# A change to a kernel

A Trainium2 kernel in raw Bass. Each change is traced through the code before it is run; then its result is given, and at the end why.

## The inputs

From the reference program:

~~~python
D_MODEL = 2048
BATCH = 1
SEQ = 256
DEPTH = 1
DEC_BATCH = 8
DEC_SEQ = 4
PAST_LEN = 256
PAGE_SIZE = 128
D_MIX = D_MODEL
CONV_CH = D_MIX // 2
CONV_W = 31
N_HEADS = 8
HEAD_DIM = (D_MIX - CONV_CH) // N_HEADS
ATT_W = N_HEADS * HEAD_DIM
ROT_DIM = HEAD_DIM // 4
ROPE_THETA = 500000.0
WINDOWS = (128, 512, 2048)
DILATIONS = (1, 4, 16)
Q_BLOCK = 128
WIN_MAX = max(WINDOWS)
ATT_SCALE = HEAD_DIM ** -0.5
IN_COLS = 2 * CONV_CH + 3 * ATT_W
N_ADA = 6
PEER_HEADS = 8
PEER_NKEYS = 128
PEER_DK = 128
PEER_TOPK = 16
N_EXPERTS = PEER_NKEYS * PEER_NKEYS
TOK_BLOCK = 128
EPS = 1e-6
kernel_name = 'hymba_conformer_dilated_peer_decode_step'
_drawn_inputs = setup_inputs
def setup_inputs(seed: int = 0) -> dict:
    key = jax.random.key(seed)
    ks = jax.random.split(key, 24)
    def nrm(k, shape, scale):
        return jax.random.normal(k, shape, jnp.float32) * scale
    lw = min(WIN_MAX, PAST_LEN)
    return {
        'x_prompt': nrm(ks[0], (BATCH, SEQ, D_MODEL), 1.0),
        'x_sample': nrm(ks[1], (DEC_BATCH, DEC_SEQ, D_MODEL), 1.0),
        'cache_k': nrm(ks[2], (DEPTH, DEC_BATCH, lw, N_HEADS, HEAD_DIM), 1.0),
        'cache_v': nrm(ks[3], (DEPTH, DEC_BATCH, lw, N_HEADS, HEAD_DIM), 1.0),
        'state_conv': nrm(ks[4], (DEPTH, DEC_BATCH, CONV_W - 1, CONV_CH), 0.5),
        'c_prompt': nrm(ks[5], (BATCH, D_MODEL), 1.0),
        'c_sample': nrm(ks[6], (DEC_BATCH, D_MODEL), 1.0),
        'w_ada': nrm(ks[7], (DEPTH, D_MODEL, N_ADA * D_MODEL), 0.1 * D_MODEL ** -0.5),
        'b_ada': nrm(ks[8], (DEPTH, N_ADA * D_MODEL), 0.01),
        'norm1_g': 1.0 + nrm(ks[9], (DEPTH, D_MODEL), 0.02),
        'w_in': nrm(ks[10], (DEPTH, D_MODEL, IN_COLS), D_MODEL ** -0.5),
        'conv_w': nrm(ks[11], (DEPTH, CONV_W, CONV_CH), CONV_W ** -0.5),
        'conv_b': nrm(ks[12], (DEPTH, CONV_CH), 0.01),
        'conv_ln_g': 1.0 + nrm(ks[13], (DEPTH, CONV_CH), 0.02),
        'conv_ln_b': nrm(ks[14], (DEPTH, CONV_CH), 0.01),
        'attn_out_g': 1.0 + nrm(ks[15], (DEPTH, N_HEADS, HEAD_DIM), 0.02),
        'w_out': nrm(ks[16], (DEPTH, D_MIX, D_MODEL), D_MIX ** -0.5),
        'norm2_g': 1.0 + nrm(ks[17], (DEPTH, D_MODEL), 0.02),
        'peer_wq': nrm(ks[18], (DEPTH, D_MODEL, PEER_HEADS * 2 * PEER_DK), D_MODEL ** -0.5),
        'peer_keys': nrm(ks[19], (DEPTH, PEER_HEADS, 2, PEER_NKEYS, PEER_DK), PEER_DK ** -0.5),
        'peer_u': nrm(ks[20], (DEPTH, N_EXPERTS, D_MODEL), D_MODEL ** -0.5),
        'peer_v': nrm(ks[21], (DEPTH, N_EXPERTS, D_MODEL), PEER_HEADS ** -0.5),
        'final_g': 1.0 + nrm(ks[22], (D_MODEL,), 0.02),
    }
def setup_inputs(seed=0):
    import zlib
    import numpy as np
    out = dict(_drawn_inputs(seed))
    spreads = {}
    factors = {'conv_b': 3.907,
     'conv_ln_g': 25.892,
     'conv_ln_b': 52.957,
     'final_g': 22.194,
     'attn_out_g': 18.397,
     'norm2_g': 14.639}
    for name, (base, spread) in spreads.items():
        noise = np.random.default_rng([zlib.crc32(name.encode()), seed]).standard_normal(out[name].shape)
        drawn = base * np.exp(spread * noise) if base else spread * noise
        out[name] = jnp.asarray(drawn.astype(out[name].dtype))
    for name, factor in factors.items():
        out[name] = (out[name] * factor).astype(out[name].dtype)
    return out
~~~

## The kernel

This version passes the check below. Parts that the changes do not touch are left out, as marked.

~~~python
from contextlib import ExitStack
import concourse.bass as bass
from concourse import mybir
F32 = mybir.dt.float32
F32R = mybir.dt.float32r
U32 = mybir.dt.uint32
ALU = mybir.AluOpType
ACT = mybir.ActivationFunctionType
AX_X = mybir.AxisListType.X
P = 128
D = 2048
KC = D // P
SEQ = 256
DB, DS = 8, 4
TS = DB * DS
T = SEQ + TS
NC = 1 + DB
PAST = 256
CONV_W = 31
HIST = CONV_W - 1
CT = 8
GW_P = HIST + SEQ
GW_S = HIST + DS
GW = GW_P + DB * GW_S
H = 8
E = 128
ROT = 32
SCALE = float(E) ** -0.5
EPS = 1e-6
N_ADA = 6
TOPK = 16
NK = 128
HALF = NK // 2
NEG = -3.0e38
UNIT = 1024
TOK_TILES = ((0, 128), (128, 128), (256, 32))
ADA_TILES = N_ADA * D // 512
ADA_FIRST = 8
ADA_MIXER = 12
Q_GLU = 2 * ADA_FIRST
Q_QKV = Q_GLU + CT
Q_ADA_MIXER = Q_QKV + 12
Q_OUT = Q_ADA_MIXER + 2 * ADA_MIXER
Q_ADA_LAST = Q_OUT + KC // 2
Q_WQ = Q_ADA_LAST + 2 * (ADA_TILES - ADA_FIRST - ADA_MIXER)
Q_PEER = Q_WQ + KC // 2
PAIRS = HALF // 2
KV_PAIRS = 3 * H // 2
G_GROUPS = T // 8
JOBS = [(0, 0), (1, 0), (2, 0), (3, 0), (0, 1), (4, 0), (5, 0), (6, 0), (7, 0), (1, 1)]
ADA_BESIDE = (1, 1, 1, 2, 1, 1, 1, 1, 2, 1)
JOB_COLS = (((0, 128, 0), (128, 384, 1)), ((0, 288, 0),))
V_G1, V_G2, V_GF = 0, 16, 32
V_LNG, V_LNB, V_CB, V_AG = 48, 56, 64, 72
V_CW = 80
V_ADA = V_CW + CT * CONV_W
V_N = V_ADA + N_ADA * KC
K_ID, K_ONE, K_IOTA, K_SEL, K_IO16 = 0, 128, 256, 384, 394
K_EPS = 410
K_N = 411
M_CP, M_NP, M_CS, M_NS, M_RC, M_RS, M_PERM = 0, 384, 768, 1056, 1344, 1632, 1920
M_N = M_PERM + P
def layer_kernel(nc, xT_d, cT_d, glu0_d, w_ada_d, w_in_d, w_out_d, w_q_d, keys_d, u_d, v_d, ck_d, cv_d,
                 vecs_d, consts_d, masks_d, y_d, k_out, v_out, convp_out, convs_out):
    spill_d = nc.dram_tensor("x1_spill", [P, KC * T], F32).ap()
    base = [16512]
    def at(name, shape, dt, offset):
        return nc.alloc_sbuf_tensor_at(name, shape, dt, offset=offset)
    def sb(name, shape, dt=F32):
        n = 4
        for s in shape[1:]:
            n *= s
        t = at(name, shape, dt, base[0])
        base[0] += (n + 63) // 64 * 64
        return t
    raw = [sb(f"raw{s}", [P, UNIT]) for s in range(4)]
    hi = [sb(f"hi{s}", [P, UNIT], F32R) for s in range(4)]
    lo = [sb(f"lo{s}", [P, UNIT], F32R) for s in range(4)]
# ... lines 79 to 81 left out
    x_at = base[0]
# ... lines 83 to 86 left out
    consts = sb("consts", [P, K_N])
# ... lines 88 to 97 left out
    zone = base[0]
# ... lines 99 to 135 left out
    G = at("G", [P, T, HALF], F32, zone)
    w_hi = [at(f"w_hi{b}", [P, 2, T], F32R, zone + 73728 + 2304 * b) for b in range(2)]
    w_lo = [at(f"w_lo{b}", [P, 2, T], F32R, zone + 78336 + 2304 * b) for b in range(2)]
    w_f = at("w_f", [P, 2, T], F32, zone + 82944)
    gl = [at(f"gl{b}", [P, 2, T], F32, zone + 85248 + 2304 * b) for b in range(2)]
    one1 = [at(f"one1_{b}", [P, 8, NK], F32, zone + 73728 + 4096 * b) for b in range(2)]
    one2 = [at(f"one2_{b}", [P, 8, HALF], F32, zone + 81920 + 2048 * b) for b in range(2)]
    i1T = at("i1T", [P, T], F32, mods_at)
    i2T = at("i2T", [P, T], F32, mods_at + 4 * T)
    gT = at("gT", [P, T], F32, mods_at + 8 * T)
    acc = at("acc", [P, KC, T], F32, x_at)
    x2 = at("x2", [P, KC, T], F32, zone)
    fin = at("fin", [P, KC, T], F32, zone + 18432)
    assert zone + 89856 <= nc.sbuf_usable_end
    ident, ones = consts[:, K_ID:K_ID + P], consts[:, K_ONE:K_ONE + P]
    iota = consts[:, K_IOTA:K_IOTA + NK]
    with ExitStack() as ctx:
        def sem(name):
            return ctx.enter_context(nc.semaphore(name))
        zb = ctx.enter_context(nc.psum_tensor("zb", [P, 4, 512], F32))
        vb = ctx.enter_context(nc.psum_tensor("vb", [P, 4, 512], F32))
# ... lines 157 to 159 left out
        lo_ready = sem("lo_ready")
        unit_used = sem("unit_used")
# ... lines 162 to 179 left out
        h_split = sem("h_split")
# ... lines 181 to 227 left out
        picks_copied = sem("picks_copied")
        spilled = sem("spilled")
        one_ready = sem("one_ready")
        g_ready = sem("g_ready")
        g_copied = sem("g_copied")
        acc_zero = sem("acc_zero")
        gelu_done = sem("gelu_done")
        w_mid = sem("w_mid")
        w_ready = sem("w_ready")
        vb_ready = sem("vb_ready")
        vb_free = sem("vb_free")
# ... lines 239 to 243 left out
        block = ctx.enter_context(nc.Block())
        def over(ap, n):
            return ap.unsqueeze(1).to_broadcast([ap.shape[0], n, ap.shape[1]])
        def per_token(ap, n, width):
            return ap.to_broadcast([P, n, width])
        def load(sp, q, s, dst_src):
            sp.wait_ge(lo_ready, 4 * q + s + 1)
            sp.dma_start(raw[s][:, :] if dst_src[0] is None else dst_src[0], dst_src[1]).then_inc(raw_in[s], 16)
        def split_hi(act, q, s):
            act.wait_ge(raw_in[s], 16 * q + 16)
            act.wait_ge(unit_used, 4 * q + s + 1)
            act.activation(hi[s][:, :], raw[s][:, :], ACT.Copy).then_inc(hi_ready, 1)
        def split_lo(dve, q, s):
            dve.wait_ge(hi_ready, 4 * q + s + 1)
            dve.tensor_tensor(lo[s][:, :], raw[s][:, :], hi[s][:, :].bitcast(F32), ALU.subtract) \
                .then_inc(lo_ready, 1)
        def project(pe, q, parity, tile=None):
            for s in range(4):
                bank = 2 * parity + s // 2
                if s % 2 == 0 and tile is not None:
                    pe.wait_ge(z_free, tile + s // 2 + 1)
                pe.wait_ge(lo_ready, 4 * q + s + 5)
                for j in range(8):
                    k = 8 * (s % 2) + j
                    w_h, w_l = hi[s][:, j * P:(j + 1) * P], lo[s][:, j * P:(j + 1) * P]
                    pe.matmul(zb[:, bank, 0:T], w_h, act_hi[:, k, :], start=(k == 0), stop=False)
                    pe.matmul(zb[:, bank, 0:T], w_h, act_lo[:, k, :], start=False, stop=False)
                    last = pe.matmul(zb[:, bank, 0:T], w_l, act_hi[:, k, :], start=False, stop=(k == KC - 1))
                last.then_inc(unit_used, 1)
        @block.sync
        def _(sp):
            def load_ada(q0, n0, count):
                with sp.Fori(0, count) as n:
                    for k in range(8):
                        load(sp, q0 + 2 * n + k // 4, k % 4, (None, w_ada_d[n + n0, k]))
            load_ada(0, 0, ADA_FIRST)
            with sp.Fori(0, CT) as j:
                for s in range(4):
                    load(sp, Q_GLU + j, s, (None, w_in_d[2 * j + s // 2][:, UNIT * (s % 2):UNIT * (s % 2 + 1)]))
            with sp.Fori(0, 12) as j:
                for s in range(4):
                    load(sp, Q_QKV + j, s,
                         (None, w_in_d[2 * CT + 2 * j + s // 2][:, UNIT * (s % 2):UNIT * (s % 2 + 1)]))
            def load_proj(q0, w_d):
                with sp.Fori(0, KC // 2) as j:
                    for s in range(4):
                        load(sp, q0 + j, s, (None, w_d[2 * j + s // 2][:, UNIT * (s % 2):UNIT * (s % 2 + 1)]))
            load_ada(Q_ADA_MIXER, ADA_FIRST, ADA_MIXER)
            load_proj(Q_OUT, w_out_d)
            load_ada(Q_ADA_LAST, ADA_FIRST + ADA_MIXER, ADA_TILES - ADA_FIRST - ADA_MIXER)
            load_proj(Q_WQ, w_q_d)
            def load_u(half, pair, q):
                for s in range(4):
                    i2 = HALF * half + 2 * pair + s // 2
                    load(sp, q, s, (None, u_d[i2][:, UNIT * (s % 2):UNIT * (s % 2 + 1)]))
            def load_v(half, pair, q):
                for s in range(4):
                    dst = raw[s][:, :].rearrange("p (a d) -> p a d", a=2)
                    load(sp, q, s, (dst, v_d[:, bass.ds(HALF * half + 2 * pair, 2), 512 * s:512 * (s + 1)]))
            for half in range(2):
                q0 = Q_PEER + HALF * half
                load_u(half, 0, q0)
                with sp.Fori(0, PAIRS - 1) as i:
                    load_u(half, i + 1, q0 + 2 * i + 1)
                    load_v(half, i, q0 + 2 * i + 2)
                load_v(half, PAIRS - 1, q0 + HALF - 1)
        @block.gpsimd
        def _(pool):
            pool.wait_ge(vecs_in, 16)
            pool.wait_ge(mods_ready, ADA_FIRST + 2)
            with pool.Fori(0, CT) as ct:
                pool.wait_ge(glu_ready, ct + 2)
                row = glu[:, bass.ds(ct, 1), GW_P:GW]
                window = bass.AP(row.tensor, row.offset, [list(row.ap[0]), [GW_S, DB], [1, DS], [1, CONV_W]])
                taps = vecs[:, bass.ds(V_CW + CONV_W * ct, CONV_W)]
                taps = bass.AP(taps.tensor, taps.offset, [list(taps.ap[0]), [0, DB], [0, DS], [1, CONV_W]])
                out = prod[:, :, :].rearrange("p (b s) w -> p b s w", b=DB)
                pool.tensor_tensor(out, window, taps, ALU.mult).then_inc(prod_step, 1)
                for k, n in enumerate((16, 8, 4, 2)):
                    pool.wait_ge(prod_step, 5 * ct + k + 1)
                    m = min(n, CONV_W - n)
                    pool.tensor_tensor(prod[:, :, 0:m], prod[:, :, 0:m], prod[:, :, n:n + m], ALU.add) \
                        .then_inc(prod_step, 1)
                pool.wait_ge(prod_step, 5 * ct + 5)
                pool.tensor_tensor(conv_y[:, bass.ds(ct, 1), SEQ:T].rearrange("p c t -> p t c"), prod[:, :, 0:1],
                                   prod[:, :, 1:2], ALU.add).then_inc(conv_s_done, 1)
                pool.wait_ge(conv_s_done, ct + 1)
            pool.dma_start(convp_out, glu[:, :, SEQ:GW_P]).then_inc(hist_out, 16)
            for ct in range(CT):
                src = glu[:, ct, GW_P:GW].rearrange("p (b w) -> p b w", b=DB)[:, :, DS:GW_S]
                pool.dma_start(convs_out[:, ct], src).then_inc(hist_out, 16)
            pool.wait_ge(qkv_evac, KV_PAIRS)
            pool.dma_start(v_out, qkvT[:, 2 * H:3 * H, :]).then_inc(v_out_done, 16)
            pool.wait_ge(rope_done, 5)
            pool.dma_start(k_out, qkvT[:, H:2 * H, :]).then_inc(k_out_done, 16)
            pool.wait_ge(prob_ready, len(JOBS))
            pool.dma_start(keysT[:, :, :], keys_d).then_inc(keys_in, 16)
            pool.wait_ge(h_split, 3)
            pool.dma_start(spill_d, xT[:, :, :].rearrange("p k t -> p (k t)")).then_inc(spilled, 16)
            pool.wait_ge(w_ready, 2 * PAIRS + 2)
            pool.dma_start(x2[:, :, :].rearrange("p k t -> p (k t)"), spill_d).then_inc(x1_in, 16)
            for k in range(4):
                pool.wait_ge(y_ready, k + 1)
                pool.dma_start(y_d[:, 4 * k:4 * k + 4], fin[:, 4 * k:4 * k + 4, :]).then_inc(y_out, 16)
            pool.wait_ge(v_out_done, 16)
            pool.wait_ge(k_out_done, 16)
            pool.wait_ge(y_out, 16 * 4)
        @block.scalar
        def _(act):
            def quad_hi(q):
                for s in range(4):
                    split_hi(act, q, s)
            eps = consts[:, K_EPS:K_EPS + 1]
            def root(total, n, ready, k):
                act.wait_ge(ready, k)
                act.activation(rs[:, :], total, ACT.Sqrt, bias=eps, scale=1.0 / n).then_inc(root_ready, 1)
            for dst, src, arrived in ((cT[:, :, :], cT_d, c_in), (xT[:, :, :], xT_d, x_in),
                                      (consts[:, :], consts_d, consts_in), (vecs[:, :], vecs_d, vecs_in),
                                      (glu[:, :, :], glu0_d, glu0_in), (masks[:, :], masks_d, masks_in)):
                act.dma_start(dst, src).then_inc(arrived, 16)
            act.sem_inc(z_free, 4)
            act.sem_inc(row_copied, 2)
# ... lines 366 to 374 left out
            def ada_tile(q, n, b):
                quad_hi(q + 1)
                quad_hi(q + 2)
                act.wait_ge(row_turned, n + 1)
                act.activation(ada_row[b][:, :], zb[0:2 * NC, b, :], ACT.Copy).then_inc(row_copied, 1)
# ... lines 380 to 406 left out
            def load_cache(first, last):
                for n in range(first, min(last, 32)):
                    if n >= 4:
                        act.wait_ge(cache_used, n - 3)
                    src = (ck_d, cv_d)[n // 8 % 2][4 * (n // 16) + n % 8 // 2, n % 2]
                    act.dma_start(cache[n % 4][:, :], src).then_inc(cache_in[n % 4], 16)
# ... lines 413 to 485 left out
            def score_copy(tt):
                n = TOK_TILES[tt][1]
                act.wait_ge(s_ready, tt + 1)
                if tt:
                    act.wait_ge(s_read, tt)
                act.activation(s_tm[0:n, :, :].rearrange("p (b k) d -> p b (k d)", b=4), vb[0:n, :, :], ACT.Copy) \
                    .then_inc(s_copied, 1)
            def gate_exp(tt):
                n = TOK_TILES[tt][1]
                act.wait_ge(gate_in, tt + 1)
                act.activation(g_exp[0:n, :, :], g_exp[0:n, :, :], ACT.Exp).then_inc(gate_out, 1)
            score_copy(0)
            for tt, (t0, n) in enumerate(TOK_TILES):
# ... lines 499 to 502 left out
                for c, dst in enumerate((i1T, i2T, gT)):
                    act.activation(dst[:, t0:t0 + n], zb[:, tt, c * P:c * P + n], ACT.Copy) \
                        .then_inc(picks_copied, 1)
            for half in range(2):
                q0, p0 = Q_PEER + HALF * half, PAIRS * half
                with act.Fori(0, T // 16) as i:
                    for b in range(2):
                        g = 2 * i + b
                        act.wait_ge(g_ready, G_GROUPS * half + g + 3)
                        act.activation(G[:, bass.ds(8 * g, 8), :], vb[:, b, :].rearrange("p (t k) -> p t k", t=8),
                                       ACT.Copy).then_inc(g_copied, 1)
                def gelu(pair, b):
                    act.wait_ge(w_ready, p0 + pair + 1)
                    act.activation(gl[b][:, :, :], zb[:, 2 * b:2 * b + 2, 0:T], ACT.Gelu).then_inc(gelu_done, 1)
                def body(i, b):
                    quad_hi(q0 + 2 * i + 2)
                    gelu(i + 1, (b + 1) % 2)
                    quad_hi(q0 + 2 * i + 3)
                quad_hi(q0 + 1)
                gelu(0, 0)
                with act.Fori(0, (PAIRS - 2) // 2) as m:
                    body(2 * m, 0)
                    body(2 * m + 1, 1)
                body(PAIRS - 2, 0)
                if half == 0:
                    quad_hi(q0 + HALF)
# ... lines 529 to 532 left out
        def _(pe):
            pe.sem_inc(unit_used, 4)
            pe.sem_inc(row_turned, 2)
            pe.sem_inc(g_ready, 2)
            def channel_sum(out, src, chunks, done):
                for k in range(chunks):
                    last = pe.matmul(out, ones, src[:, k, :], start=(k == 0), stop=(k == chunks - 1))
                last.then_inc(done, 1)
# ... lines 541 to 545 left out
            def ada_tile(q, n, b):
                pe.wait_ge(row_copied, n + 1)
                for k in range(8):
                    s = k % 4
                    pe.wait_ge(lo_ready, 4 * q + k + 5)
                    for j in range(2):
                        first, final = k == 0 and j == 0, k == 7 and j == 1
# ... lines 553 to 627 left out
            def turn(n):
                sample = JOBS[n][1]
                pe.wait_ge(prob_ready, n + 1)
                if n:
                    pe.wait_ge(pT_ready, n)
                pe.transpose(vb[:, 2, 0:128], ex[n % 2][:, 0:128], ident)
                pe.transpose(vb[:, 2, 128:256], ex[n % 2][:, 128:256], ident)
                if sample:
                    last = pe.transpose(vb[0:TS, 2, 256:384], ex[n % 2][:, 256:288], ident)
                else:
                    last = pe.transpose(vb[:, 2, 256:384], ex[n % 2][:, 256:384], ident)
                last.then_inc(prob_turned, 1)
# ... lines 640 to 698 left out
            def key_scores(tt):
                t0, n = TOK_TILES[tt]
                if tt:
                    pe.wait_ge(s_copied, tt)
                for hp in range(2 * H):
                    last = pe.matmul(vb[0:n, hp // 4, P * (hp % 4):P * (hp % 4) + P], qpT[:, hp, t0:t0 + n],
                                     keysT[:, hp, :], start=True, stop=True)
                last.then_inc(s_ready, 1)
# ... lines 707 to 709 left out
            for tt, (t0, n) in enumerate(TOK_TILES):
# ... lines 711 to 715 left out
                last.then_inc(picks_turned, 1)
            pe.wait_ge(picks_copied, 3 * 3)
            for half in range(2):
                q0, p0 = Q_PEER + HALF * half, PAIRS * half
                if half:
                    pe.wait_ge(vb_free, 16 * PAIRS + 4)
                with pe.Fori(0, T // 16) as i:
                    for b in range(2):
                        g = G_GROUPS * half + 2 * i + b
                        pe.wait_ge(g_copied, g + 1)
                        pe.wait_ge(one_ready, g + 1)
                        for t in range(8):
                            last = pe.matmul(vb[:, b, HALF * t:HALF * t + HALF], one1[b][:, t, :], one2[b][:, t, :],
                                             start=True, stop=True)
                        last.then_inc(g_ready, 1)
                def mix_experts(i, b, q):
                    pe.wait_ge(w_ready, p0 + i + 3)
                    for s in range(4):
                        pe.wait_ge(lo_ready, 4 * q + s + 5)
                        for d in range(4):
                            if d % 2 == 0:
                                pe.wait_ge(vb_free, 16 * (p0 + i) + 4 * s + d + 1)
                            for e in range(2):
                                v_h = hi[s][:, 512 * e + P * d:512 * e + P * d + P]
                                v_l = lo[s][:, 512 * e + P * d:512 * e + P * d + P]
                                pe.matmul(vb[:, d, 0:T], v_h, w_hi[b][:, e, :], start=(e == 0), stop=False)
                                pe.matmul(vb[:, d, 0:T], v_h, w_lo[b][:, e, :], start=False, stop=False)
                                last = pe.matmul(vb[:, d, 0:T], v_l, w_hi[b][:, e, :], start=False, stop=(e == 1))
                            if d == 1:
                                last.then_inc(vb_ready, 1)
                        last.then_inc(unit_used, 1)
                def body(i, b):
                    pe.wait_ge(gelu_done, p0 + i + 2)
                    project(pe, q0 + 2 * i + 1, (b + 1) % 2)
                    mix_experts(i, b, q0 + 2 * i + 2)
                pe.wait_ge(g_copied, G_GROUPS * (half + 1) + 2)
                pe.wait_ge(gelu_done, p0 + 1)
                project(pe, q0, 0)
                with pe.Fori(0, (PAIRS - 2) // 2) as m:
                    body(2 * m, 0)
                    body(2 * m + 1, 1)
                body(PAIRS - 2, 0)
                mix_experts(PAIRS - 1, 1, q0 + HALF - 1)
# ... lines 759 to 761 left out
        def _(dve):
            steps = [0]
            def mark(ins):
                steps[0] += 1
                return ins.then_inc(dve_step, 1)
            def settle():
                dve.wait_ge(dve_step, steps[0])
            def quad_lo(q):
                for s in range(4):
                    split_lo(dve, q, s)
            def inverse_rms(k):
                dve.wait_ge(root_ready, k)
                mark(dve.reciprocal(rs[:, :], rs[:, :]))
                settle()
            def times_rms():
                mark(dve.tensor_tensor(hF[:, :, :], xT[:, :, :], over(rs[:, :], KC), ALU.mult))
                settle()
            def modulate(op, by):
                mark(dve.tensor_tensor(hF[:, :, 0:SEQ], hF[:, :, 0:SEQ], by[:, :, 0:1].to_broadcast([P, KC, SEQ]), op))
                view = hF[:, :, SEQ:T].rearrange("p k (b s) -> p k b s", b=DB)
                return dve.tensor_tensor(view, view, by[:, :, 1:NC].unsqueeze(3).to_broadcast([P, KC, DB, DS]), op)
            def part_lo(k0, k1, src):
                return dve.tensor_tensor(act_lo[:, k0:k1, :], src, act_hi[:, k0:k1, :].bitcast(F32), ALU.subtract)
# ... lines 785 to 801 left out
            def ada_tile(q, n, b):
                quad_lo(q + 1)
                quad_lo(q + 2)
                dve.wait_ge(row_turned, n + 3)
                dve.tensor_tensor(mods[:, bass.ds(4 * n, 4), :],
                                  zb[:, 3, 64 * b:64 * b + 4 * NC].rearrange("p (c r) -> p c r", c=4),
                                  vecs[:, bass.ds(V_ADA + 4 * n, 4)].unsqueeze(2).to_broadcast([P, 4, NC]),
                                  ALU.add).then_inc(mods_ready, 1)
# ... lines 810 to 813 left out
            def mod(i):
                return mods[:, KC * i:KC * i + KC, :]
            def scale_rows(out, i, g):
                mark(dve.scalar_tensor_tensor(out[:, :, :], mod(i), 1.0,
                                              vecs[:, g:g + KC].unsqueeze(2).to_broadcast([P, KC, NC]),
                                              ALU.add, ALU.mult))
            def gate_rows(out, i):
                mark(dve.tensor_scalar(out[:, :, :], mod(i), 1.0, None, ALU.add))
# ... lines 822 to 1038 left out
            dve.wait_ge(spilled, 16)
            dve.memset(acc[:, :, :], 0.0).then_inc(acc_zero, 1)
            dve.wait_ge(acc_zero, 1)
            dve.wait_ge(picks_copied, 3 * 3)
            for half in range(2):
                q0, p0 = Q_PEER + HALF * half, PAIRS * half
                if half:
                    dve.wait_ge(unit_used, 4 * (Q_PEER + HALF) + 4)
                ks = consts[:, K_IOTA + HALF * half:K_IOTA + HALF * (half + 1)]
                with dve.Fori(0, T // 16) as i:
                    for b in range(2):
                        g = 2 * i + b
                        dve.wait_ge(g_ready, G_GROUPS * half + g + 1)
                        for t in range(8):
                            dve.tensor_scalar(one1[b][:, t, :], iota, i1T[:, bass.ds(8 * g + t, 1)],
                                              gT[:, bass.ds(8 * g + t, 1)], ALU.is_equal, ALU.mult)
                        dve.tensor_tensor(one2[b][:, :, :], over(ks, 8),
                                          i2T[:, bass.ds(8 * g, 8)].unsqueeze(2).to_broadcast([P, 8, HALF]),
                                          ALU.is_equal).then_inc(one_ready, 1)
                def weigh(pair, b):
                    k = p0 + pair
                    dve.wait_ge(gelu_done, k + 3)
                    dve.wait_ge(w_ready, k + 2)
                    gates = G[:, :, bass.ds(2 * pair, 2)].rearrange("p t e -> p e t")
                    dve.tensor_tensor(w_f[:, :, :], gl[b][:, :, :], gates, ALU.mult)
                    dve.tensor_tensor(w_hi[b][:, :, :], gl[b][:, :, :], gates, ALU.mult).then_inc(w_mid, 1)
                    dve.wait_ge(w_mid, k + 1)
                    dve.tensor_tensor(w_lo[b][:, :, :], w_f[:, :, :], w_hi[b][:, :, :].bitcast(F32), ALU.subtract) \
                        .then_inc(w_ready, 1)
                def add_sums(pair, q, s, q_next):
                    for d in range(2):
                        if d == 0:
                            dve.wait_ge(vb_ready, 4 * (p0 + pair) + s + 1)
                        else:
                            if s and q_next is not None:
                                split_lo(dve, q_next, s - 1)
                            dve.wait_ge(unit_used, 4 * q + s + 5)
                        out = acc[:, 4 * s + 2 * d:4 * s + 2 * d + 2, :]
                        dve.tensor_tensor(out, out, vb[:, 2 * d:2 * d + 2, 0:T], ALU.add).then_inc(vb_free, 2)
                def body(i, b):
                    weigh(i, b)
                    quad_lo(q0 + 2 * i + 2)
                    for s in range(4):
                        add_sums(i, q0 + 2 * i + 2, s, q0 + 2 * i + 3)
                    split_lo(dve, q0 + 2 * i + 3, 3)
                dve.wait_ge(g_copied, G_GROUPS * (half + 1) + 2)
                quad_lo(q0 + 1)
                with dve.Fori(0, (PAIRS - 2) // 2) as m:
                    body(2 * m, 0)
                    body(2 * m + 1, 1)
                body(PAIRS - 2, 0)
                weigh(PAIRS - 1, 1)
                for s in range(4):
                    add_sums(PAIRS - 1, q0 + HALF - 1, s, q0 + HALF if half == 0 else None)
                if half == 0:
                    split_lo(dve, q0 + HALF, 3)
            dve.wait_ge(x1_in, 16)
            dve.wait_ge(vb_free, 32 * PAIRS + 4)
# ... lines 1097 to 1100 left out
            settle()
            dve.tensor_tensor(x2[:, :, :], x2[:, :, :], acc[:, :, :], ALU.add).then_inc(x2_ready, 1)
            inverse_rms(5)
            for k in range(KC):
# ... lines 1105 to 1108 left out
_OUTS = [("y", (P, KC, T)), ("k", (P, H, T)), ("v", (P, H, T)), ("conv_p", (P, CT, HIST)),
         ("conv_s", (P, CT, DB, HIST))]
def kernel(**a):
# ... lines 1112 to 1115 left out
    def channels(x, *rest):
        return x.reshape(-1, x.shape[-1] // P, P).transpose(2, 1, 0)
    def tiles(w):
        return w.reshape(KC, P, -1, P).transpose(2, 1, 0, 3).reshape(-1, P, KC * P)
# ... lines 1120 to 1130 left out
    for at, v in ((V_G1, a["norm1_g"]), (V_G2, a["norm2_g"]), (V_GF, a["final_g"]), (V_LNG, a["conv_ln_g"]),
                  (V_LNB, a["conv_ln_b"]), (V_CB, a["conv_b"]), (V_AG, a["attn_out_g"]), (V_ADA, a["b_ada"])):
# ... lines 1133 to 1135 left out
    consts = np.zeros((P, K_N), np.float32)
# ... lines 1137 to 1139 left out
    consts[:2 * NC, K_SEL:K_SEL + NC] = np.tile(np.eye(NC), (2, 1))
    consts[:, K_IO16:K_IO16 + TOPK] = np.arange(TOPK)
    consts[:, K_EPS] = EPS
    def patterns(d):
        return sum(((d >= 0) & (d % dil == 0) & (d // dil <= win // dil)).astype(np.float32)
                   for win, dil in ((128, 1), (512, 4), (2048, 16)))
# ... lines 1146 to 1158 left out
    masks[:ROT, M_RC:M_RC + T] = np.tile(np.cos(ang), (2, 1))
# ... lines 1160 to 1172 left out
    args = [nc.dram_tensor(k, v.shape, F32, kind="ExternalInput").ap() for k, v in ins.items()]
    args += [nc.dram_tensor(f"out_{k}", s, F32, kind="ExternalOutput").ap() for k, s in _OUTS]
# ... lines 1175 to 1185 left out
~~~

## The check

Each version is built for the chip and then run in the instruction-level simulator with its race detector on. The run must end, and the outputs must be finite and agree with the reference within bounds. A version can fail by a data race, a semaphore race, a deadlock, NaN or inf, wrong values, a read of memory that it has not written, or a refusal by the build. The simulator fills memory that was never written with NaN and refuses most reads of bytes that still belong to an earlier tile. The race detector takes semaphore waits and drains, with what follows from them, as order. Queue order serves between TensorE's matmuls and transposes, except in the row-tile case below; on another engine it does not order a compute instruction's write after an earlier compute instruction's read, whatever the distance. It also counts as data races, when nothing orders them, two engines on one PSUM bank and 32-partition quadrant, reads included; two matmuls from different row tiles of one tiling mode into one bank and quadrant; and two Pool instructions in which different Q7 cores both read or both write the same 16 partitions, the cores being counted from each operand's start partition. A wait on an engine's compute instruction covers its earlier compute instructions. Most reads of SBUF or PSUM bytes last written under another tensor's name are refused, padding included.

## Change 1, to the kernel above

~~~diff
--- before.py
+++ after.py
@@ -31,6 +31,10 @@
 TOPK = 16
 NK = 128
 HALF = NK // 2
+TB = 32
+TBLKS = T // TB
+CHUNK = 4
+CHUNKS = HALF // CHUNK
 NEG = -3.0e38
 UNIT = 1024
 TOK_TILES = ((0, 128), (128, 128), (256, 32))
@@ -44,7 +48,7 @@
 Q_ADA_LAST = Q_OUT + KC // 2
 Q_WQ = Q_ADA_LAST + 2 * (ADA_TILES - ADA_FIRST - ADA_MIXER)
 Q_PEER = Q_WQ + KC // 2
-PAIRS = HALF // 2
+PAIRS = NK // 2
 KV_PAIRS = 3 * H // 2
 G_GROUPS = T // 8
 JOBS = [(0, 0), (1, 0), (2, 0), (3, 0), (0, 1), (4, 0), (5, 0), (6, 0), (7, 0), (1, 1)]
@@ -63,6 +67,7 @@
 def layer_kernel(nc, xT_d, cT_d, glu0_d, w_ada_d, w_in_d, w_out_d, w_q_d, keys_d, u_d, v_d, ck_d, cv_d,
                  vecs_d, consts_d, masks_d, y_d, k_out, v_out, convp_out, convs_out):
     spill_d = nc.dram_tensor("x1_spill", [P, KC * T], F32).ap()
+    gates_d = nc.dram_tensor("gates_2nd", [TBLKS, P, CHUNKS, CHUNK * TB], F32).ap()
     base = [16512]
     def at(name, shape, dt, offset):
         return nc.alloc_sbuf_tensor_at(name, shape, dt, offset=offset)
@@ -133,13 +138,14 @@
     f_b = at("f_b", [P, H * TOPK], F32, zone + 75776)
     picks = at("picks", [P, 3, H * TOPK], F32, zone + 76288)
     g_exp = at("g_exp", [P, H, TOPK], F32, zone + 77824)
-    G = at("G", [P, T, HALF], F32, zone)
+    G = at("G", [P, CHUNKS, TBLKS, CHUNK, TB], F32, zone)
     w_hi = [at(f"w_hi{b}", [P, 2, T], F32R, zone + 73728 + 2304 * b) for b in range(2)]
     w_lo = [at(f"w_lo{b}", [P, 2, T], F32R, zone + 78336 + 2304 * b) for b in range(2)]
     w_f = at("w_f", [P, 2, T], F32, zone + 82944)
     gl = [at(f"gl{b}", [P, 2, T], F32, zone + 85248 + 2304 * b) for b in range(2)]
     one1 = [at(f"one1_{b}", [P, 8, NK], F32, zone + 73728 + 4096 * b) for b in range(2)]
-    one2 = [at(f"one2_{b}", [P, 8, HALF], F32, zone + 81920 + 2048 * b) for b in range(2)]
+    one2 = [at(f"one2_{b}", [P, 8, NK], F32, zone + 81920 + 4096 * b) for b in range(2)]
+    stage = [at(f"stage{b}", [P, CHUNKS, CHUNK, TB], F32, x_at + 8192 * b) for b in range(2)]
     i1T = at("i1T", [P, T], F32, mods_at)
     i2T = at("i2T", [P, T], F32, mods_at + 4 * T)
     gT = at("gT", [P, T], F32, mods_at + 8 * T)
@@ -230,6 +236,9 @@
         one_ready = sem("one_ready")
         g_ready = sem("g_ready")
         g_copied = sem("g_copied")
+        g2_copied = sem("g2_copied")
+        g2_out = [sem(f"g2_out{b}") for b in range(2)]
+        g2_in = sem("g2_in")
         acc_zero = sem("acc_zero")
         gelu_done = sem("gelu_done")
         w_mid = sem("w_mid")
@@ -292,21 +301,19 @@
             load_proj(Q_OUT, w_out_d)
             load_ada(Q_ADA_LAST, ADA_FIRST + ADA_MIXER, ADA_TILES - ADA_FIRST - ADA_MIXER)
             load_proj(Q_WQ, w_q_d)
-            def load_u(half, pair, q):
+            def load_u(pair, q):
                 for s in range(4):
-                    i2 = HALF * half + 2 * pair + s // 2
+                    i2 = 2 * pair + s // 2
                     load(sp, q, s, (None, u_d[i2][:, UNIT * (s % 2):UNIT * (s % 2 + 1)]))
-            def load_v(half, pair, q):
+            def load_v(pair, q):
                 for s in range(4):
                     dst = raw[s][:, :].rearrange("p (a d) -> p a d", a=2)
-                    load(sp, q, s, (dst, v_d[:, bass.ds(HALF * half + 2 * pair, 2), 512 * s:512 * (s + 1)]))
-            for half in range(2):
-                q0 = Q_PEER + HALF * half
-                load_u(half, 0, q0)
-                with sp.Fori(0, PAIRS - 1) as i:
-                    load_u(half, i + 1, q0 + 2 * i + 1)
-                    load_v(half, i, q0 + 2 * i + 2)
-                load_v(half, PAIRS - 1, q0 + HALF - 1)
+                    load(sp, q, s, (dst, v_d[:, bass.ds(2 * pair, 2), 512 * s:512 * (s + 1)]))
+            load_u(0, Q_PEER)
+            with sp.Fori(0, PAIRS - 1) as i:
+                load_u(i + 1, Q_PEER + 2 * i + 1)
+                load_v(i, Q_PEER + 2 * i + 2)
+            load_v(PAIRS - 1, Q_PEER + NK - 1)
         @block.gpsimd
         def _(pool):
             pool.wait_ge(vecs_in, 16)
@@ -340,7 +347,15 @@
             pool.dma_start(keysT[:, :, :], keys_d).then_inc(keys_in, 16)
             pool.wait_ge(h_split, 3)
             pool.dma_start(spill_d, xT[:, :, :].rearrange("p k t -> p (k t)")).then_inc(spilled, 16)
-            pool.wait_ge(w_ready, 2 * PAIRS + 2)
+            for b in range(2):
+                pool.wait_ge(g2_out[b], 16 * ((TBLKS + 1 - b) // 2))
+            pool.memset(acc[:, :, :], 0.0).then_inc(acc_zero, 1)
+            with pool.Fori(0, CHUNKS) as c:
+                pool.wait_ge(w_ready, 2 * c + 4)
+                pool.dma_start(G[:, bass.ds(c, 1), :, :, :].rearrange("p c b e t -> p (c b) (e t)"),
+                               gates_d[:, :, bass.ds(c, 1), :].rearrange("b p c x -> p (b c) x")).then_inc(g2_in, 16)
+                pool.wait_ge(g2_in, 16 * c + 16)
+            pool.wait_ge(w_ready, PAIRS // 2 + PAIRS // 4 + 2)
             pool.dma_start(x2[:, :, :].rearrange("p k t -> p (k t)"), spill_d).then_inc(x1_in, 16)
             for k in range(4):
                 pool.wait_ge(y_ready, k + 1)
@@ -503,29 +518,41 @@
                 for c, dst in enumerate((i1T, i2T, gT)):
                     act.activation(dst[:, t0:t0 + n], zb[:, tt, c * P:c * P + n], ACT.Copy) \
                         .then_inc(picks_copied, 1)
-            for half in range(2):
-                q0, p0 = Q_PEER + HALF * half, PAIRS * half
-                with act.Fori(0, T // 16) as i:
-                    for b in range(2):
-                        g = 2 * i + b
-                        act.wait_ge(g_ready, G_GROUPS * half + g + 3)
-                        act.activation(G[:, bass.ds(8 * g, 8), :], vb[:, b, :].rearrange("p (t k) -> p t k", t=8),
-                                       ACT.Copy).then_inc(g_copied, 1)
-                def gelu(pair, b):
-                    act.wait_ge(w_ready, p0 + pair + 1)
-                    act.activation(gl[b][:, :, :], zb[:, 2 * b:2 * b + 2, 0:T], ACT.Gelu).then_inc(gelu_done, 1)
-                def body(i, b):
-                    quad_hi(q0 + 2 * i + 2)
-                    gelu(i + 1, (b + 1) % 2)
-                    quad_hi(q0 + 2 * i + 3)
-                quad_hi(q0 + 1)
-                gelu(0, 0)
-                with act.Fori(0, (PAIRS - 2) // 2) as m:
-                    body(2 * m, 0)
-                    body(2 * m + 1, 1)
-                body(PAIRS - 2, 0)
-                if half == 0:
-                    quad_hi(q0 + HALF)
+            def gate_block(blk, b, first):
+                if not first:
+                    act.wait_ge(g2_out[b], 8 * blk - 8 * b)
+                for k in range(4):
+                    g = 4 * blk + k
+                    act.wait_ge(g_ready, g + 3)
+                    rows = vb[:, 2 * (k % 2):2 * (k % 2) + 2, :].rearrange("p a (t i) -> p (a t) i", t=4)
+                    for half, out in enumerate((G[:, :, bass.ds(blk, 1), :, 8 * k:8 * k + 8]
+                                                .rearrange("p c b e t -> p t (c b) e"),
+                                                stage[b][:, :, :, 8 * k:8 * k + 8].rearrange("p c e t -> p t c e"))):
+                        src = rows[:, :, HALF * half:HALF * (half + 1)].rearrange("p t (c e) -> p t c e", e=CHUNK)
+                        last = act.activation(out, src, ACT.Copy)
+                    last.then_inc(g_copied, 1)
+                act.wait_ge(g_copied, 4 * blk + 6)
+                act.dma_start(gates_d[blk], stage[b][:, :, :, :].rearrange("p c e t -> p c (e t)")) \
+                    .then_inc(g2_out[b], 16)
+            gate_block(0, 0, True)
+            gate_block(1, 1, True)
+            with act.Fori(0, (TBLKS - 3) // 2) as m:
+                gate_block(2 * m + 2, 0, False)
+                gate_block(2 * m + 3, 1, False)
+            gate_block(TBLKS - 1, 0, False)
+            def gelu(pair, b):
+                act.wait_ge(w_ready, pair + 1)
+                act.activation(gl[b][:, :, :], zb[:, 2 * b:2 * b + 2, 0:T], ACT.Gelu).then_inc(gelu_done, 1)
+            def body(i, b):
+                quad_hi(Q_PEER + 2 * i + 2)
+                gelu(i + 1, (b + 1) % 2)
+                quad_hi(Q_PEER + 2 * i + 3)
+            quad_hi(Q_PEER + 1)
+            gelu(0, 0)
+            with act.Fori(0, (PAIRS - 2) // 2) as m:
+                body(2 * m, 0)
+                body(2 * m + 1, 1)
+            body(PAIRS - 2, 0)
             act.wait_ge(x2_ready, 1)
             act.activation(sq[:, :, :], x2[:, :, :], ACT.Square).then_inc(sq_ready, 1)
             root(zb[:, 0, 0:T], D, stat_ready, 3)
@@ -715,47 +742,43 @@
                     last = pe.transpose(zb[:, tt, c * P:c * P + n], picks[0:n, c, :], ident[0:n, 0:n])
                 last.then_inc(picks_turned, 1)
             pe.wait_ge(picks_copied, 3 * 3)
-            for half in range(2):
-                q0, p0 = Q_PEER + HALF * half, PAIRS * half
-                if half:
-                    pe.wait_ge(vb_free, 16 * PAIRS + 4)
-                with pe.Fori(0, T // 16) as i:
-                    for b in range(2):
-                        g = G_GROUPS * half + 2 * i + b
-                        pe.wait_ge(g_copied, g + 1)
-                        pe.wait_ge(one_ready, g + 1)
-                        for t in range(8):
-                            last = pe.matmul(vb[:, b, HALF * t:HALF * t + HALF], one1[b][:, t, :], one2[b][:, t, :],
-                                             start=True, stop=True)
-                        last.then_inc(g_ready, 1)
-                def mix_experts(i, b, q):
-                    pe.wait_ge(w_ready, p0 + i + 3)
-                    for s in range(4):
-                        pe.wait_ge(lo_ready, 4 * q + s + 5)
-                        for d in range(4):
-                            if d % 2 == 0:
-                                pe.wait_ge(vb_free, 16 * (p0 + i) + 4 * s + d + 1)
-                            for e in range(2):
-                                v_h = hi[s][:, 512 * e + P * d:512 * e + P * d + P]
-                                v_l = lo[s][:, 512 * e + P * d:512 * e + P * d + P]
-                                pe.matmul(vb[:, d, 0:T], v_h, w_hi[b][:, e, :], start=(e == 0), stop=False)
-                                pe.matmul(vb[:, d, 0:T], v_h, w_lo[b][:, e, :], start=False, stop=False)
-                                last = pe.matmul(vb[:, d, 0:T], v_l, w_hi[b][:, e, :], start=False, stop=(e == 1))
-                            if d == 1:
-                                last.then_inc(vb_ready, 1)
-                        last.then_inc(unit_used, 1)
-                def body(i, b):
-                    pe.wait_ge(gelu_done, p0 + i + 2)
-                    project(pe, q0 + 2 * i + 1, (b + 1) % 2)
-                    mix_experts(i, b, q0 + 2 * i + 2)
-                pe.wait_ge(g_copied, G_GROUPS * (half + 1) + 2)
-                pe.wait_ge(gelu_done, p0 + 1)
-                project(pe, q0, 0)
-                with pe.Fori(0, (PAIRS - 2) // 2) as m:
-                    body(2 * m, 0)
-                    body(2 * m + 1, 1)
-                body(PAIRS - 2, 0)
-                mix_experts(PAIRS - 1, 1, q0 + HALF - 1)
+            with pe.Fori(0, G_GROUPS // 2) as i:
+                for b in range(2):
+                    g = 2 * i + b
+                    pe.wait_ge(g_copied, g + 1)
+                    pe.wait_ge(one_ready, g + 1)
+                    for t in range(8):
+                        last = pe.matmul(vb[:, 2 * b + t // 4, NK * (t % 4):NK * (t % 4) + NK], one1[b][:, t, :],
+                                         one2[b][:, t, :], start=True, stop=True)
+                    last.then_inc(g_ready, 1)
+            def mix_experts(i, b, q):
+                pe.wait_ge(w_ready, i + 3)
+                for s in range(4):
+                    pe.wait_ge(lo_ready, 4 * q + s + 5)
+                    for d in range(4):
+                        if d % 2 == 0:
+                            pe.wait_ge(vb_free, 16 * i + 4 * s + d + 1)
+                        for e in range(2):
+                            v_h = hi[s][:, 512 * e + P * d:512 * e + P * d + P]
+                            v_l = lo[s][:, 512 * e + P * d:512 * e + P * d + P]
+                            pe.matmul(vb[:, d, 0:T], v_h, w_hi[b][:, e, :], start=(e == 0), stop=False)
+                            pe.matmul(vb[:, d, 0:T], v_h, w_lo[b][:, e, :], start=False, stop=False)
+                            last = pe.matmul(vb[:, d, 0:T], v_l, w_hi[b][:, e, :], start=False, stop=(e == 1))
+                        if d == 1:
+                            last.then_inc(vb_ready, 1)
+                    last.then_inc(unit_used, 1)
+            def body(i, b):
+                pe.wait_ge(gelu_done, i + 2)
+                project(pe, Q_PEER + 2 * i + 1, (b + 1) % 2)
+                mix_experts(i, b, Q_PEER + 2 * i + 2)
+            pe.wait_ge(g_copied, G_GROUPS + 2)
+            pe.wait_ge(gelu_done, 1)
+            project(pe, Q_PEER, 0)
+            with pe.Fori(0, (PAIRS - 2) // 2) as m:
+                body(2 * m, 0)
+                body(2 * m + 1, 1)
+            body(PAIRS - 2, 0)
+            mix_experts(PAIRS - 1, 1, Q_PEER + NK - 1)
             pe.wait_ge(sq_ready, 3)
             channel_sum(zb[:, 0, 0:T], sq, KC, stat_ready)
         @block.vector
@@ -1036,64 +1059,62 @@
                 dve.tensor_tensor(picks[0:n, 2, :].rearrange("n (h k) -> n h k", h=H), g_exp[0:n, :, :],
                                   small[0:n, H:2 * H].unsqueeze(2).to_broadcast([n, H, TOPK]), ALU.mult) \
                     .then_inc(picks_ready, 1)
-            dve.wait_ge(spilled, 16)
-            dve.memset(acc[:, :, :], 0.0).then_inc(acc_zero, 1)
+            dve.wait_ge(picks_copied, 3 * 3)
+            with dve.Fori(0, G_GROUPS // 2) as i:
+                for b in range(2):
+                    g = 2 * i + b
+                    dve.wait_ge(g_ready, g + 1)
+                    for t in range(8):
+                        dve.tensor_scalar(one1[b][:, t, :], iota, i1T[:, bass.ds(8 * g + t, 1)],
+                                          gT[:, bass.ds(8 * g + t, 1)], ALU.is_equal, ALU.mult)
+                    dve.tensor_tensor(one2[b][:, :, :], over(iota, 8),
+                                      i2T[:, bass.ds(8 * g, 8)].unsqueeze(2).to_broadcast([P, 8, NK]),
+                                      ALU.is_equal).then_inc(one_ready, 1)
+            def weigh(pair, b, chunk):
+                dve.wait_ge(gelu_done, pair + 3)
+                dve.wait_ge(w_ready, pair + 2)
+                gates = G[:, bass.ds(chunk, 1), :, 2 * b:2 * b + 2, :].rearrange("p c b e t -> p e (c b) t")
+                values = gl[b][:, :, :].rearrange("p e (b t) -> p e b t", t=TB)
+                for out in (w_f, w_hi[b]):
+                    last = dve.tensor_tensor(out[:, :, :].rearrange("p e (b t) -> p e b t", t=TB), values, gates,
+                                             ALU.mult)
+                last.then_inc(w_mid, 1)
+                dve.wait_ge(w_mid, pair + 1)
+                dve.tensor_tensor(w_lo[b][:, :, :], w_f[:, :, :], w_hi[b][:, :, :].bitcast(F32), ALU.subtract) \
+                    .then_inc(w_ready, 1)
+            def add_sums(pair, q, s, q_next):
+                for d in range(2):
+                    if d == 0:
+                        dve.wait_ge(vb_ready, 4 * pair + s + 1)
+                    else:
+                        if s and q_next is not None:
+                            split_lo(dve, q_next, s - 1)
+                        dve.wait_ge(unit_used, 4 * q + s + 5)
+                    out = acc[:, 4 * s + 2 * d:4 * s + 2 * d + 2, :]
+                    dve.tensor_tensor(out, out, vb[:, 2 * d:2 * d + 2, 0:T], ALU.add).then_inc(vb_free, 2)
+            def body(i, b, chunk):
+                weigh(i, b, chunk)
+                quad_lo(Q_PEER + 2 * i + 2)
+                for s in range(4):
+                    add_sums(i, Q_PEER + 2 * i + 2, s, Q_PEER + 2 * i + 3)
+                split_lo(dve, Q_PEER + 2 * i + 3, 3)
+            dve.wait_ge(g_copied, G_GROUPS + 2)
+            quad_lo(Q_PEER + 1)
             dve.wait_ge(acc_zero, 1)
-            dve.wait_ge(picks_copied, 3 * 3)
-            for half in range(2):
-                q0, p0 = Q_PEER + HALF * half, PAIRS * half
-                if half:
-                    dve.wait_ge(unit_used, 4 * (Q_PEER + HALF) + 4)
-                ks = consts[:, K_IOTA + HALF * half:K_IOTA + HALF * (half + 1)]
-                with dve.Fori(0, T // 16) as i:
-                    for b in range(2):
-                        g = 2 * i + b
-                        dve.wait_ge(g_ready, G_GROUPS * half + g + 1)
-                        for t in range(8):
-                            dve.tensor_scalar(one1[b][:, t, :], iota, i1T[:, bass.ds(8 * g + t, 1)],
-                                              gT[:, bass.ds(8 * g + t, 1)], ALU.is_equal, ALU.mult)
-                        dve.tensor_tensor(one2[b][:, :, :], over(ks, 8),
-                                          i2T[:, bass.ds(8 * g, 8)].unsqueeze(2).to_broadcast([P, 8, HALF]),
-                                          ALU.is_equal).then_inc(one_ready, 1)
-                def weigh(pair, b):
-                    k = p0 + pair
-                    dve.wait_ge(gelu_done, k + 3)
-                    dve.wait_ge(w_ready, k + 2)
-                    gates = G[:, :, bass.ds(2 * pair, 2)].rearrange("p t e -> p e t")
-                    dve.tensor_tensor(w_f[:, :, :], gl[b][:, :, :], gates, ALU.mult)
-                    dve.tensor_tensor(w_hi[b][:, :, :], gl[b][:, :, :], gates, ALU.mult).then_inc(w_mid, 1)
-                    dve.wait_ge(w_mid, k + 1)
-                    dve.tensor_tensor(w_lo[b][:, :, :], w_f[:, :, :], w_hi[b][:, :, :].bitcast(F32), ALU.subtract) \
-                        .then_inc(w_ready, 1)
-                def add_sums(pair, q, s, q_next):
-                    for d in range(2):
-                        if d == 0:
-                            dve.wait_ge(vb_ready, 4 * (p0 + pair) + s + 1)
-                        else:
-                            if s and q_next is not None:
-                                split_lo(dve, q_next, s - 1)
-                            dve.wait_ge(unit_used, 4 * q + s + 5)
-                        out = acc[:, 4 * s + 2 * d:4 * s + 2 * d + 2, :]
-                        dve.tensor_tensor(out, out, vb[:, 2 * d:2 * d + 2, 0:T], ALU.add).then_inc(vb_free, 2)
-                def body(i, b):
-                    weigh(i, b)
-                    quad_lo(q0 + 2 * i + 2)
-                    for s in range(4):
-                        add_sums(i, q0 + 2 * i + 2, s, q0 + 2 * i + 3)
-                    split_lo(dve, q0 + 2 * i + 3, 3)
-                dve.wait_ge(g_copied, G_GROUPS * (half + 1) + 2)
-                quad_lo(q0 + 1)
-                with dve.Fori(0, (PAIRS - 2) // 2) as m:
-                    body(2 * m, 0)
-                    body(2 * m + 1, 1)
-                body(PAIRS - 2, 0)
-                weigh(PAIRS - 1, 1)
-                for s in range(4):
-                    add_sums(PAIRS - 1, q0 + HALF - 1, s, q0 + HALF if half == 0 else None)
-                if half == 0:
-                    split_lo(dve, q0 + HALF, 3)
+            with dve.Fori(0, CHUNKS) as c:
+                body(2 * c, 0, c)
+                body(2 * c + 1, 1, c)
+            with dve.Fori(0, CHUNKS - 1) as c:
+                dve.wait_ge(g2_in, 16 * c + 16)
+                body(2 * c + 2 * CHUNKS, 0, c)
+                body(2 * c + 2 * CHUNKS + 1, 1, c)
+            dve.wait_ge(g2_in, 16 * CHUNKS)
+            body(PAIRS - 2, 0, CHUNKS - 1)
+            weigh(PAIRS - 1, 1, CHUNKS - 1)
+            for s in range(4):
+                add_sums(PAIRS - 1, Q_PEER + NK - 1, s, None)
             dve.wait_ge(x1_in, 16)
-            dve.wait_ge(vb_free, 32 * PAIRS + 4)
+            dve.wait_ge(vb_free, 16 * PAIRS + 4)
             for view, spread in ((acc[:, :, 0:SEQ], m_g5[:, :, 0:1].to_broadcast([P, KC, SEQ])),
                                  (acc[:, :, SEQ:T].rearrange("p k (b s) -> p k b s", b=DB),
                                   m_g5[:, :, 1:NC].unsqueeze(3).to_broadcast([P, KC, DB, DS]))):
~~~

### Trace

1. The diff, hunk by hunk.
 - Constants: `TB = 32`, `TBLKS = 9`, `CHUNK = 4`, `CHUNKS = 16`; `PAIRS` goes from 32 to 64.
 - New DRAM `gates_d` [9, 128, 16, 128].
 - `G` becomes [P, 16, 9, 4, 32]; `one2` doubles to 4096 bytes each; new `stage[0..1]` lie at `x_at` and `x_at + 8192`.
 - New semaphores `g2_copied` (no printed use), `g2_out[2]`, `g2_in`.
 - sp: `load_u` and `load_v` run in one sequence of 64 pairs.
 - Pool: waits on `g2_out`, memset of `acc`, 16 loads of `G` chunks from `gates_d`, new threshold before the `x2` load.
 - ACT: `gate_block` copies each PSUM group into `G` and `stage`, then stores `stage` to `gates_d`.
 - PE: one gate pass of 36 groups into all four `vb` banks; one expert pass.
 - DVE: the waits `spilled` and (at its old place) `acc_zero` and the memset are removed; one gate pass; `weigh` takes a chunk; a second pass waits on `g2_in`.

2. Sizes. `G` holds 16·9·4·32 = 18432 floats, 73728 bytes, as before. `one2[1]` ends at 81920 + 8192 = 90112 past `zone`, while the printed assert covers 89856. Is there room for 256 more bytes? `zone` depends on allocations in lines left out, so the total cannot be formed. This stays a small open risk. `stage` spans 16384 bytes, inside the 18432 of `acc` at `x_at`.

3. PE and ACT in the gate pass. Group g writes banks 2(g%2) and 2(g%2)+1, each 4 × 128 columns = 512 fp32, one bank. PE waits `g_copied, g + 1`; the old final wait `G_GROUPS * (half + 1) + 2` shows a starting value of 2. So group 2 waits for 3, that is, for group 0's copy. ACT group g waits `g_ready, g + 3`, with a printed start of 2. Group 0 needs 3, group 35 needs 38, and 36 + 2 = 38. The copy reads `2 * (k % 2)`; with g = 4·blk + k the parity agrees. Bank use alternates under semaphores, so no two engines meet on a bank.

4. DVE one-hots. `dve.wait_ge(g_ready, g + 1)`: at g = 2 it needs 3, so group 0's matmuls are done before `one1[0]` is rewritten. `one_ready` rides on the last DVE instruction of the group. Closed.

5. Stage reuse. Blocks 0 and 1 take no wait; block 2 waits `g2_out[0]` for 16; block 3 waits `g2_out[1]` for 24 − 8 = 16; block 8 waits for 64 after blocks 0, 2, 4, 6. Each semaphore has one store in flight. The store waits `g_copied, 4 * blk + 6`: block 0 needs 6 = 2 + 4, all its copies. `last.then_inc` sits on the stage copy, after the `G` copy on the same engine, so that wait covers both. Closed for reuse among stages.

6. First use of the `stage` bytes. What is at `x_at` when ACT first writes? `acc` was placed at `x_at` with the old comment in code form: `dve.wait_ge(spilled, 16)` immediately before `dve.memset(acc[:, :, :], 0.0)`. The only printed reader of the residual before that is `pool.dma_start(spill_d, xT[:, :, :]...).then_inc(spilled, 16)`, and the allocation right after `x_at = base[0]` is left out; the guarded memset indicates that `xT` is there. The suspicion: does anything still wait for the spill DMA?
 Printed waits on `spilled` before the change: one, on DVE. The diff removes it and adds none. ACT's `gate_block(0, 0, True)` skips even the `g2_out` wait and waits only on `g_ready, 3`.

7. Indirect order for step 6. `g_ready` comes from PE, which waits `picks_copied` (ACT), `one_ready` (DVE) and `g_copied` (ACT). None of these follows the completion of a Pool DMA issued after `h_split` reached 3. On Pool the spill is followed directly by the `g2_out` waits, which are met by ACT's own stores, after the stage writes. Pool's `keys_in` DMA precedes the spill. So no printed edge leads from the end of the spill's read of `xT` to ACT's write of `stage[0]`. Lines 499 to 502 and 822 to 1038 are left out and unchanged; had they held a wait on `spilled`, the old DVE wait would have been needless. The suspicion stands.

8. Further effects of the same removal. The Pool `memset(acc)` writes the rest of `x_at` with no wait on `spilled` either: issuing a DMA on Pool does not mean it has read. And `pool.dma_start(x2..., spill_d)` reads DRAM that the spill wrote; the Trainium skill's DMA page says that two DMAs through one engine or queue are not ordered, only the completion semaphore is. Before, that edge ran spilled → DVE → `w_ready` → Pool. Now no engine waits on `spilled` itself. Between the two, Pool waits for the full count of each `G` chunk load on the same queue.

9. Chunk reload. `w_ready` starts at 2 (the first `weigh` waits for 2). Chunk c waits 2c + 4, so pairs 2c and 2c+1 have been weighed: c = 0 needs 4, c = 15 needs 34. Pool waits each load, `16 * c + 16`, before the next. Pool first waits 80 and 64 on `g2_out`, five and four stores, so `gates_d` is complete. DVE reads chunk c at pair 32 + 2c after `g2_in` 16c + 16; the last, 256, precedes pair 62. Closed.

10. Indices. First half: pair 2c + b uses expert columns 4c + 2b + e = 2·pair + e. Second half adds 64, matching `iota` 64..127 in `stage`. Values agree.

11. Tail. `x2` covers 18432 bytes, chunks 0 to 3 of 4608 bytes, last read by pair 39; the wait for 50 means 48 pairs weighed. `vb_free` ends at 16·64 + 4. Quads run to `Q_PEER + 127`; body 62 projects 125 and mixes 126, then 127. No cycle appears: Pool's memset needs only ACT's stores, and DVE's `acc_zero` wait follows its `quad_lo`.

12. Operand legality. The new Pool memset is in SBUF; ACT reads PSUM at fp32; each pattern is partition plus three dims. The merges `(c b)` have one side of size 1; builder handling of that is unknown and is not charged.

13. Ranking. The unordered overlap of the spill's read of `xT` with ACT's first write to `stage[0]` comes first and holds on every schedule, since a detector judges order by waits. The `acc` memset follows it. The 256 bytes of space and the size-1 merges are lesser risks of a refusal at the build. The forecast is a data race, resting on the `spilled` wait having been the only one.

Verdict before the run: it fails with a data race (chance of passing: 12 in 100).

### Result

The version failed with a data race.

~~~text
RaceCondition: Single-core race (core 0)
WRITE(stage0_131) without proper synchronization with prior op READ(xT_63) that updates spilled to 16, but this WRITE only waited on spilled >= 0. The prior op is SDMA packets on SWDGE queue 0 (qPoolDynamic) engines 0,1,2,3,4,5,6,7,8,9,10,11,12,13,14,15 (#12 on engine 0).
Prior Instruction I-760 :  PL DMACopy wait:S[h_split]>=3 out=[dt.float32@x1_spill_set:[[4608, 128], [1, 4608]]] in=[dt.float32@xT_63_set:[[4608, 128], [1, 4608]]] queue=qPoolDynamic mode=Copy oob_is_err=True cce_op=AluOpType.bypass single_packet=False ant_dge_precooked=False  update:S[spilled]+=16
Current Instruction I-2077 : ACT Activation out=[dt.float32@stage0_131_set:[[2048, 128], [1, 8], [32, 64]]] in=[dt.float32@vb_set+64:[[2048, 128], [128, 8], [1, 64]], 0, 1, 0] func=ActivationFunctionType.Copy  update:S[g_copied]++1
~~~

## Trying a fix

Steps 6 to 8 found this: the read of `xT_63` is Pool's spill DMA, the write to `stage0_131` is the first copy into `stage[0]` on ACT, and a wait for `spilled` to reach 16 is missing. It must come before ACT's first copy; Pool's memset and `x2` load then inherit it through `g2_out`.

~~~diff
--- before.py
+++ after.py
@@ -535,4 +535,5 @@
                 act.dma_start(gates_d[blk], stage[b][:, :, :, :].rearrange("p c e t -> p c (e t)")) \
                     .then_inc(g2_out[b], 16)
+            act.wait_ge(spilled, 16)
             gate_block(0, 0, True)
             gate_block(1, 1, True)
~~~

The full count of 16 puts the spill's read and its DRAM write before both stages. ACT's stores follow, and Pool's waits for 80 and 64 carry the order to the memset and the reload. The spill needs only earlier work, so no cycle forms. DVE's one-hots still start without that wait, and the longer `one2[1]` may meet a left-out buffer. The gate reload has not run yet either; its counts close. Chance of passing: 86 in 100.

The patched version passed the check.

The run confirms that ordering ACT's first stage copy after `spilled` reaches 16 clears the race, and that the reload, the memset and the tail pass with it. The missing wait is for `spilled` to reach 16; the message's `spilled >= 0` says only that the write had waited for no count of it. The patch cures the fault. The wait also holds the first copy into `G`, which does not touch the bytes of `xT`, so the gate copies no longer overlap the spill. The assert still names 89856 where `one2[1]` ends at 90112, and is another line to mend. The patched version was not run on a chip.

## Why change 1 failed

The Trainium skill's DMA page gives the rule: only the full count of the completion semaphore says that a DMA is done.

Before the change, `dve.wait_ge(spilled, 16)` stood before `dve.memset(acc[:, :, :], 0.0)`, and the gate pass came after it. The change deletes that wait, and ACT's first copies into `stage[0]` write bytes that the spill DMA reads as `xT`.

On a chip the hazard is real, because nothing holds ACT back while the DMA may still be reading `xT`. Whether it would corrupt `x1_spill` in practice was not run.

The trace in hindsight. Steps 6 and 7 decided it: the removed `spilled` wait and the absence of another edge to ACT. Step 6 is false in "The only printed reader of the residual before that is" the spill: `times_rms` also reads `xT`; the spill is the reader whose completion the lost wait covered.

Step 6 inferred from the guarded memset that `xT` lies at `x_at`, since its allocation is left out; the message confirms the overlap. Step 7 inferred that lines 499 to 502 and 822 to 1038 hold no such wait, and the message agrees.

The pass settles step 2's doubt, since the longer `one2[1]` met no refusal although the assert does not cover its last 256 bytes, and step 12's doubt about the `(c b)` merges, which build. Step 8's memset hazard is gone from the patched version: the memset follows ACT's wait through `g2_out`.

To carry over. When a change gives bytes a new first writer, or deletes a wait together with the write it guarded, check that each new writer still comes after the full completion count of any earlier DMA that reads or writes those bytes, by its own wait or by one that it inherits.
